# A change to a kernel

A Trainium2 kernel in Tile. Each change is traced through the code before it is run; then its result is given, and at the end why.

## The inputs

From the reference program:

~~~python
D_MODEL = 1024
BATCH = 1
SEQ = 512
DEPTH = 1
M_HEADS = 4
M_HEAD_DIM = 256
M_WIDTH = M_HEADS * M_HEAD_DIM
M_CHUNK = 64
CONV_WIDTH = 4
N_HEADS = 8
N_KV_GROUPS = 2
N_HPG = N_HEADS // N_KV_GROUPS
N_HEAD_DIM = 64
N_WIDTH = N_HEADS * N_HEAD_DIM
N_KV_WIDTH = N_KV_GROUPS * N_HEAD_DIM
CMP_BLOCK = 32
CMP_STRIDE = 16
CMP_HIDDEN = 128
SEL_BLOCK = 64
SEL_TOPK = 16
WINDOW = 512
Q_BLOCK = 128
ROPE_THETA = 500000.0
ROPE_DIM = N_HEAD_DIM // 4
NORM_EPS = 1e-6
NEG = -1e30
FORCE = 1e9
IN_SPLITS = (
    ("m_q", M_WIDTH), ("m_k", M_WIDTH), ("m_v", M_WIDTH), ("m_o", M_WIDTH), ("m_z", M_WIDTH),
    ("m_i", M_HEADS), ("m_f", M_HEADS),
    ("n_q", N_WIDTH), ("n_kc", N_KV_WIDTH), ("n_vc", N_KV_WIDTH),
    ("n_ks", N_KV_WIDTH), ("n_vs", N_KV_WIDTH), ("n_kw", N_KV_WIDTH), ("n_vw", N_KV_WIDTH),
    ("n_g", 3 * N_HEADS), ("n_z", N_WIDTH),
    ("g_a", D_MODEL), ("g_b", D_MODEL),
)
IN_WIDTH = sum(w for _, w in IN_SPLITS)
~~~

The reference program's inputs, by name, type and shape:

~~~text
x: float32 [1, 512, 1024]
positions: int32 [1, 512]
norm_g: float32 [1, 1024]
w_in: float32 [1, 1024, 8992]
conv_q_w: float32 [1, 4, 1024]
conv_q_b: float32 [1, 1024]
conv_k_w: float32 [1, 4, 1024]
conv_k_b: float32 [1, 1024]
b_igate: float32 [1, 4]
b_fgate: float32 [1, 4]
mh_norm_g: float32 [1, 1024]
cmp_pos_k: float32 [1, 32, 64]
cmp_w1_k: float32 [1, 2048, 128]
cmp_w2_k: float32 [1, 128, 64]
cmp_pos_v: float32 [1, 32, 64]
cmp_w1_v: float32 [1, 2048, 128]
cmp_w2_v: float32 [1, 128, 64]
b_nsa_gate: float32 [1, 24]
w_branch_a: float32 [1, 1024, 1024]
w_branch_b: float32 [1, 512, 1024]
w_out: float32 [1, 1024, 1024]
final_norm_g: float32 [1024]
~~~

## The kernel

This version passes the check below.

~~~python
from collections import deque
import numpy as np
import concourse.bacc as _bacc
import concourse.bass as bass
import concourse.tile as tile
from concourse import mybir
from concourse._compat import with_exitstack
from concourse.bass_utils import run_bass_kernel_spmd
F32 = mybir.dt.float32
F32R = mybir.dt.float32r
I32 = mybir.dt.int32
AF = mybir.ActivationFunctionType
OP = mybir.AluOpType
AX = mybir.AxisListType.X
T = 512
D = 1024
NT = T // 128
ND = D // 128
EPS = 1e-6
BIG = 1e30
NEGINF = -3.0e38
FILL = 4
LAG = 2
NORM_FILL = 30
MQ, MK, MV, MO, MZ, MI = 0, 1024, 2048, 3072, 4096, 5120
NQ, NKC, NVC, NKS, NVS, NKW, NVW = 5128, 5640, 5768, 5896, 6024, 6152, 6280
NG, NZ, GA, GB = 6408, 6432, 6944, 7968
NCMP = 31
CI, CTRI, CROT, CCAUS, CDM, CCM, CC01, CINV, CEND = np.cumsum(
    [0, 128, 128, 128, 512, 128, 128, 128, 8]
).tolist()
def _constants():
    c = np.zeros((128, CEND), np.float32)
    p = np.arange(128)
    c[:, CI : CI + 128] = np.eye(128)
    c[:, CTRI : CTRI + 128] = p[:, None] <= p[None, :]
    for base in (0, 64):
        for i in range(8):
            c[base + i + 8, CROT + base + i] = -1.0
            c[base + i, CROT + base + i + 8] = 1.0
    c[:, CCAUS + 384 : CCAUS + 512] = np.where(p[None, :] > p[:, None], -BIG, 0.0)
    c[:, CDM : CDM + 128] = np.where(p[:, None] > p[None, :], BIG, 0.0)
    for qb in range(NT):
        n = np.arange(32)
        ok = (16 * n[None, :] + 31 <= 128 * qb + p[:, None]) & (n[None, :] < NCMP)
        c[:, CCM + qb * 32 : CCM + qb * 32 + 32] = np.where(ok, 0.0, -BIG)
        c[:, CC01 + qb * 32 : CC01 + qb * 32 + 32] = ok
    inv = np.power(np.float32(500000.0), -np.arange(8, dtype=np.float32) * np.float32(0.125))
    c[:, CINV : CINV + 8] = inv[None, :].astype(np.float32)
    return c
@with_exitstack
def build(
    ctx, tc, x, positions, norm_g, w_in, conv_q_w, conv_q_b, conv_k_w, conv_k_b, b_igate,
    b_fgate, mh_norm_g, cmp_pos_k, cmp_w1_k, cmp_w2_k, cmp_pos_v, cmp_w1_v, cmp_w2_v,
    b_nsa_gate, w_branch_a, w_branch_b, w_out, final_norm_g, consts, out,
):
    nc = tc.nc
    pe, act, dve, pool = nc.tensor, nc.scalar, nc.vector, nc.gpsimd
    A = act.activation
    pers = ctx.enter_context(tc.tile_pool(name="pers", bufs=1))
    wp = ctx.enter_context(tc.tile_pool(name="wp", bufs=2))
    psum = ctx.enter_context(tc.tile_pool(name="psum", bufs=2, space=bass.MemoryType.PSUM))
    def bank(tag, bufs):
        return psum.tile([128, 512], F32, name=tag, tag=tag, bufs=bufs)
    PP = lambda: bank("pp", 3)
    PS = lambda: bank("ps", 2)
    PT = lambda: bank("pt", 2)
    PO = lambda: bank("po", 1)
    def f(ap):
        return ap.bitcast(F32)
    cst = pers.tile([128, CEND], F32, name="cst")
    ident = cst[:, CI : CI + 128]
    hTh = pers.tile([128, ND, T], F32R, name="hTh")
    hTl = pers.tile([128, ND, T], F32R, name="hTl")
    mhalf = pers.tile([128, 4], F32, name="mhalf")
    pool.memset(mhalf, -0.5)
    def rsqrt(pl, v, n, tag):
        r = pl.tile([128, n], F32, name=tag + "r", tag=tag + "r")
        t = pl.tile([128, n], F32, name=tag + "t", tag=tag + "t")
        pool.tensor_tensor(r, v, mhalf[:, :n], OP.pow)
        dve.tensor_tensor(t, v, r, OP.mult)
        dve.tensor_tensor(t, t, r, OP.mult)
        dve.tensor_scalar(t, t, -0.5, 1.5, OP.mult, OP.add)
        dve.tensor_tensor(r, r, t, OP.mult)
        return r
    def split(src, hi, lo, eng="a"):
        if eng == "a":
            A(hi, src, AF.Copy)
        elif eng == "p":
            pool.tensor_scalar(hi, src, 1.0, 1.0, OP.mult, OP.mult)
        else:
            dve.tensor_copy(hi, src)
        dve.tensor_tensor(lo, src, f(hi), OP.subtract)
    wv = w_in[0].rearrange("(k p) c -> p k c", p=128)
    def weights(src, eng="a"):
        nk, n = src.shape[1], src.shape[2]
        raw = wp.tile([128, nk, n], F32, name="wr", tag="wr", bufs=4)
        nc.sync.dma_start(raw, src)
        hi = wp.tile([128, nk, n], F32R, name="wh", tag="wh", bufs=3)
        lo = wp.tile([128, nk, n], F32R, name="wl", tag="wl", bufs=3)
        split(raw, hi, lo, eng)
        return hi, lo
    def wcols(c0):
        return weights(wv[:, :, c0 : c0 + 128])
    def wwide(view, c0):
        ws = [weights(view[:, k : k + 4, c0 : c0 + 256]) for k in (0, 4)]
        return (lambda k: ws[k // 4][0][:, k % 4, :]), (lambda k: ws[k // 4][1][:, k % 4, :])
    def mm3(ps, lh, ll, rh, rl, ks, start=True, stop=True):
        n = len(ks)
        for i, k in enumerate(ks):
            a, b, c, d = lh(k), ll(k), rh(k), rl(k)
            pe.matmul(ps, a, c, start=start and i == 0, stop=False)
            pe.matmul(ps, a, d, start=False, stop=False)
            pe.matmul(ps, b, c, start=False, stop=stop and i == n - 1)
    class Stream:
        def __init__(self, ahead):
            self.ahead, self.jobs, self.ready, self.cur = ahead, deque(), deque(), None
        def add(self, load, gen):
            self.jobs.append((load, gen))
        def fetch(self):
            while self.jobs and len(self.ready) < self.ahead:
                load, gen = self.jobs.popleft()
                self.ready.append((load(), gen))
        def step(self, n):
            while n:
                if self.cur is None:
                    self.fetch()
                    if not self.ready:
                        return
                    w, gen = self.ready.popleft()
                    self.cur = gen(w)
                    self.fetch()
                n -= 1
                if next(self.cur, self) is self:
                    self.cur = None
        def run(self, jobs=1):
            for _ in range(jobs):
                self.step(1)
                while self.cur is not None:
                    self.step(1)
        def drain(self):
            while self.cur is not None or self.jobs or self.ready:
                self.step(1)
    def passes(ps, lh, ll, rh, rl, nk):
        for k in range(nk):
            a, b, c, d = lh(k), ll(k), rh(k), rl(k)
            pe.matmul(ps, a, c, start=k == 0, stop=False)
            yield
            pe.matmul(ps, a, d, start=False, stop=False)
            yield
            pe.matmul(ps, b, c, start=False, stop=k == nk - 1)
            if k < nk - 1:
                yield
    def cols(c0, post, parts=1):
        def gen(w):
            ps = PP()
            n = T // parts
            for i in range(parts):
                ts = slice(i * n, i * n + n)
                yield from passes(
                    ps[:, ts], lambda k: w[0][:, k, :], lambda k: w[1][:, k, :],
                    lambda k: hTh[:, k, ts], lambda k: hTl[:, k, ts], ND,
                )
                if i < parts - 1:
                    yield
            post(ps)
        stream.add(lambda: wcols(c0), gen)
    stream = Stream(2)
    prm = pers.tile([128, 8, 11], F32, name="prm")
    cpos = pers.tile([128, 32], F32, name="cpos")
    rotR = pers.tile([128, 128], F32R, name="rotR")
    gates = pers.tile([128, NT, 24], F32, name="gates")
    li = pers.tile([128, NT, 4], F32, name="li")
    lf = pers.tile([128, NT, 4], F32, name="lf")
    ghl = pers.tile([36, T], F32R, name="ghl")
    sel = pers.tile([36, 4], F32R, name="sel")
    Fc = pers.tile([128, NT, 4], F32, name="Fc")
    cs = pers.tile([128, NT, 4], F32, name="cs")
    em = pers.tile([128, NT, 4], F32, name="em")
    nsa = tc.tile_pool(name="nsa", bufs=1)
    np_ = nsa.__enter__()
    vsw = np_.tile([128, NT, 2, 2, 2, 64], F32R, name="vsw")
    Ct = np_.tile([128, T], F32, name="Ct")
    St = np_.tile([128, T], F32, name="St")
    rp = tc.tile_pool(name="rope", bufs=2)
    rpp = rp.__enter__()
    KC = [[np_.tile([128, 2, 32], F32R, name=f"KC{g}{i}") for i in range(2)] for g in range(2)]
    VC = [np_.tile([64, 2, 2, 64], F32R, name=f"VC{g}") for g in range(2)]
    with tc.tile_pool(name="ph0", bufs=2, side="right") as p0, tc.tile_pool(
        name="small", bufs=1, side="right"
    ) as sp:
        SW = 288
        xts = [p0.tile([128, D], F32, name="xt", tag="xt", bufs=4) for _ in range(NT)]
        raw = sp.tile([128, ND, SW], F32, name="sraw")
        grow = p0.tile([1, D], F32, name="grow", bufs=1)
        act.preload_act_table_set("natural_log_exp_and_others")
        for hs in (slice(0, 512), slice(512, D)):
            nc.sync.dma_start(xts[0][:, hs], x[0, 0:128, hs])
        nc.sync.dma_start(grow, norm_g)
        nc.sync.dma_start(cst[:, :CROT], consts[:, :CROT])
        for k in (0, 4):
            ks = slice(k, k + 4)
            nc.sync.dma_start(raw[:, ks, 0:128], wv[:, ks, NVS : NVS + 128])
            nc.sync.dma_start(raw[:, ks, 128:280], wv[:, ks, NVW : NVW + 152])
            nc.sync.dma_start(raw[:, ks, 280:288], wv[:, ks, MI : MI + 8])
        for tb in range(1, NT):
            nc.sync.dma_start(xts[tb], x[0, tb * 128 : (tb + 1) * 128, :])
        one = p0.tile([1, 128], F32, name="one", bufs=1)
        pool.memset(one, 1.0)
        gB = []
        for hf in range(2):
            ps = PS()
            pe.matmul(ps, one, grow[:, hf * 512 : hf * 512 + 512], start=True, stop=True)
            gB.append(ps)
        shi = sp.tile([128, ND, SW], F32R, name="shi")
        slo = sp.tile([128, ND, SW], F32R, name="slo")
        def small_split(k):
            ks = slice(k, k + 2)
            if k % 4:
                A(shi[:, ks], raw[:, ks], AF.Copy)
            else:
                pool.tensor_scalar(shi[:, ks], raw[:, ks], 1.0, 1.0, OP.mult, OP.mult)
            eng = pool if k % 4 else dve
            eng.tensor_tensor(slo[:, ks], raw[:, ks], f(shi[:, ks]), OP.subtract)
        epst = p0.tile([128, 1], F32, name="epst", bufs=1)
        pool.memset(epst, EPS)
        ssq = p0.tile([128, NT], F32, name="ssq", bufs=1)
        rs = []
        def stats(tb):
            sq = p0.tile([128, D], F32, name="sq", tag="sq", bufs=1)
            A(sq, xts[tb], AF.Square, accum_out=ssq[:, tb : tb + 1])
            v = p0.tile([128, 1], F32, name="v", tag="v", bufs=4)
            ln = p0.tile([128, 1], F32, name="ln", tag="ln", bufs=4)
            A(ln, ssq[:, tb : tb + 1], AF.Ln, bias=epst[:, 0:1], scale=1.0 / D)
            e = pool if tb else dve
            e.tensor_scalar(v, ssq[:, tb : tb + 1], 1.0 / D, EPS, OP.mult, OP.add)
            r = p0.tile([128, 1], F32, name="r", tag="r", bufs=4)
            A(r, ln, AF.Exp, scale=-0.5)
            e.tensor_tensor(v, r, v, OP.mult)
            e.tensor_tensor(v, r, v, OP.mult)
            e.tensor_scalar(v, v, -0.5, 1.5, OP.mult, OP.add)
            e.tensor_tensor(r, r, v, OP.mult)
            rs.append(r)
        stats(0)
        small_split(0)
        small_split(2)
        for tb in range(NT):
            xt, r = xts[tb], rs[tb]
            if tb + 1 < NT:
                stats(tb + 1)
            for hf in range(2):
                hs = slice(hf * 512, hf * 512 + 512)
                dve.scalar_tensor_tensor(xt[:, hs], xt[:, hs], r[:, 0:1], gB[hf], OP.mult, OP.mult)
                ps = PT()
                for k in range(4):
                    kk = hf * 4 + k
                    pe.transpose(ps[:, k * 128 : (k + 1) * 128], xt[:, kk * 128 : (kk + 1) * 128], ident)
                ks = slice(hf * 4, hf * 4 + 4)
                ts = slice(tb * 128, (tb + 1) * 128)
                split(
                    ps.rearrange("p (k t) -> p k t", k=4), hTh[:, ks, ts], hTl[:, ks, ts]
                )
                if tb == 0 and hf == 0:
                    small_split(4)
                    small_split(6)
        cols(NKC, lambda ps: blocks(0)(ps), 2)
        cols(NVC, lambda ps: blocks(1)(ps))
        cols(NKS, lambda ps: kpost(0)(ps))
        cols(NKW, lambda ps: kpost(1)(ps))
        stream.fetch()
        gp = sp.tile([128, NT, 32], F32, name="gp")
        bif = sp.tile([128, 8], F32, name="bif")
        bng = sp.tile([128, 24], F32, name="bng")
        nc.sync.dma_start(bif[:, 0:4], b_igate[0].partition_broadcast(128))
        nc.sync.dma_start(bif[:, 4:8], b_fgate[0].partition_broadcast(128))
        nc.sync.dma_start(bng, b_nsa_gate[0].partition_broadcast(128))
        for tb in range(NT):
            ps = PP()
            mm3(
                ps[:, :SW],
                lambda k: hTh[:, k, tb * 128 : (tb + 1) * 128],
                lambda k: hTl[:, k, tb * 128 : (tb + 1) * 128],
                lambda k: shi[:, k, :], lambda k: slo[:, k, :], range(ND),
            )
            pv = ps[:, 0:256].rearrange("p (b g d) -> p b g d", b=2, g=2)
            for b in range(2):
                split(pv[:, b], vsw[:, tb, b, :, 0, :], vsw[:, tb, b, :, 1, :])
            dve.tensor_tensor(gp[:, tb, 0:24], ps[:, 256:280], bng, OP.add)
            dve.tensor_tensor(gp[:, tb, 24:32], ps[:, 280:288], bif, OP.add)
        nc.sync.dma_start(cst[:, CROT:], consts[:, CROT:])
        rows = sp.tile([11, D], F32, name="rows")
        crow = sp.tile([32, 128], F32, name="crow")
        pi = sp.tile([4, 128], I32, name="pi")
        nc.sync.dma_start(pi, positions[0].rearrange("(a b) -> a b", a=4))
        nc.sync.dma_start(crow[0:16, :], cmp_pos_k[0].rearrange("(a b) d -> a (b d)", b=2))
        nc.sync.dma_start(crow[16:32, :], cmp_pos_v[0].rearrange("(a b) d -> a (b d)", b=2))
        r0 = 0
        for a in (conv_q_w, conv_q_b, conv_k_w, conv_k_b, mh_norm_g):
            src = a[0] if len(a.shape) == 3 else a
            nc.sync.dma_start(rows[r0 : r0 + src.shape[0], :], src)
            r0 += src.shape[0]
        pool.tensor_scalar(rotR, cst[:, CROT : CROT + 128], 1.0, 1.0, OP.mult, OP.mult)
        ps = PT()
        for k in range(8):
            pe.transpose(ps[:, k * 11 : (k + 1) * 11], rows[:, k * 128 : (k + 1) * 128], ident[:11, :11])
        pe.transpose(ps[:, 96:128], crow, ident[:32, :32])
        pf = sp.tile([4, 128], F32, name="pf")
        dve.tensor_copy(pf, pi)
        pe.transpose(ps[:, 128:132], pf, ident[:4, :4])
        dve.tensor_copy(prm, ps[:, 0:88].rearrange("p (k r) -> p k r", k=8))
        dve.tensor_scalar(prm[:, :, 10], prm[:, :, 10], 0.25, None, OP.mult)
        dve.tensor_copy(cpos, ps[:, 96:128])
        posT = sp.tile([128, NT], F32, name="posT")
        dve.tensor_copy(posT, ps[:, 128:132])
        ang = sp.tile([128, 2, NT, 8], F32, name="ang")
        kk = sp.tile([128, 2, NT, 8], F32, name="kk")
        sc = sp.tile([128, 2, NT, 8], F32, name="sc")
        inv = cst[:, CINV : CINV + 8]
        for i in range(2):
            dve.tensor_tensor(
                ang[:, i], posT.unsqueeze(2).broadcast_to([128, NT, 8]),
                inv.unsqueeze(1).broadcast_to([128, NT, 8]), OP.mult,
            )
            dve.tensor_scalar(kk[:, i], ang[:, i], 1.0 / (2 * np.pi), 0.25 * i, OP.mult, OP.add)
        MAGIC = 12582912.0
        dve.tensor_scalar(kk, kk, MAGIC, -MAGIC, OP.add, OP.add)
        tp = 2 * np.pi
        c1 = np.float32(6.28125)
        c2 = np.float32(np.round((tp - float(c1)) * 2**21) / 2**21)
        c3 = np.float32(tp - float(c1) - float(c2))
        for cc in (c1, c2, c3):
            dve.scalar_tensor_tensor(ang, kk, -float(cc), ang, OP.mult, OP.add)
        dve.tensor_scalar(ang[:, 1], ang[:, 1], float(np.float32(np.pi / 2)), None, OP.add)
        dve.tensor_scalar(ang, ang, 3.1415925, -3.1415925, OP.min, OP.max)
        A(sc, ang, AF.Sin)
        cpad = sp.tile([128, NT, 2, 64], F32, name="cpad")
        spad = sp.tile([128, NT, 2, 64], F32, name="spad")
        pool.memset(cpad, 1.0)
        pool.memset(spad, 0.0)
        for g in range(2):
            for o in (0, 8):
                dve.tensor_copy(cpad[:, :, g, o : o + 8], sc[:, 1])
                dve.tensor_copy(spad[:, :, g, o : o + 8], sc[:, 0])
        for src, dst in ((cpad, Ct), (spad, St)):
            ps = PT()
            for tb in range(NT):
                pe.transpose(
                    ps[:, tb * 128 : (tb + 1) * 128], src[:, tb].rearrange("p g d -> p (g d)"), ident
                )
            A(dst, ps, AF.Copy)
        A(gates, gp[:, :, 0:24], AF.Tanh, scale=0.5)
        dve.tensor_scalar(gates, gates, 0.5, 0.5, OP.mult, OP.add)
        dve.tensor_copy(li, gp[:, :, 24:28])
        fa = sp.tile([128, NT, 4], F32, name="fa")
        fe = sp.tile([128, NT, 4], F32, name="fe")
        fz = sp.tile([128, NT, 4], F32, name="fz")
        fq = sp.tile([128, NT, 4], F32, name="fq")
        A(fa, gp[:, :, 28:32], AF.Abs)
        A(fe, fa, AF.Exp, scale=-1.0)
        dve.tensor_scalar(fz, fe, 2.0, None, OP.add)
        dve.reciprocal(fz, fz)
        dve.tensor_tensor(fz, fe, fz, OP.mult)
        dve.tensor_tensor(fq, fz, fz, OP.mult)
        dve.tensor_scalar(fa, fq, 2.0 / 17, 2.0 / 15, OP.mult, OP.add)
        for n in (13, 11, 9, 7, 5, 3, 1):
            dve.tensor_tensor(fa, fa, fq, OP.mult)
            dve.tensor_scalar(fa, fa, 2.0 / n, None, OP.add)
        dve.tensor_tensor(fz, fa, fz, OP.mult)
        dve.scalar_tensor_tensor(lf, gp[:, :, 28:32], 0.0, fz, OP.min, OP.subtract)
    ybp = ctx.enter_context(tc.tile_pool(name="ybp", bufs=1, side="right"))
    ybh = ybp.tile([128, 4, T], F32R, name="ybh")
    ybl = ybp.tile([128, 4, T], F32R, name="ybl")
    gtp = tc.tile_pool(name="gtp", bufs=1, side="right")
    gate = gtp.__enter__().tile([128, ND, T], F32, name="gate")
    for t in KC[0] + KC[1] + VC:
        pool.memset(f(t), 0.0)
    def silu2(dst, ps, pl, tag, bufs=2):
        t = pl.tile([128, T], F32, name="sl", tag=tag, bufs=bufs)
        A(t, ps, AF.Tanh, scale=0.5)
        dve.scalar_tensor_tensor(dst, t, 1.0, ps, OP.add, OP.mult)
    def gate_o(ct):
        cols(MO + ct * 128, lambda ps: A(gate[:, ct], ps, AF.Tanh, scale=0.5))
    def gate_z(ct):
        def post(ps):
            z = rpp.tile([128, T], F32, name="z", tag="z", bufs=1)
            silu2(z, ps, rpp, "slt", 1)
            dve.scalar_tensor_tensor(gate[:, ct], gate[:, ct], 1.0, z, OP.add, OP.mult)
        cols(MZ + ct * 128, post)
    def rope_a(ps):
        h = rpp.tile([128, T], F32R, name="rh", tag="rh")
        l = rpp.tile([128, T], F32R, name="rl", tag="rl")
        split(ps, h, l)
        a = rpp.tile([128, T], F32, name="ra", tag="ra")
        dve.tensor_tensor(a, ps, Ct, OP.mult)
        return h, l, a
    def rope_b(h, l, a):
        pr = PP()
        pe.matmul(pr, rotR, h, start=True, stop=False)
        pe.matmul(pr, rotR, l, start=False, stop=True)
        b = rpp.tile([128, T], F32, name="rb", tag="rb", bufs=1)
        dve.tensor_tensor(b, pr, St, OP.mult)
        dve.tensor_tensor(a, a, b, OP.add)
        return a
    cmp_pool = tc.tile_pool(name="cmp", bufs=1, side="right")
    cp = cmp_pool.__enter__()
    Xs, W1, W2, roped = [], [], [], {}
    for i, (w1, w2) in enumerate(((cmp_w1_k, cmp_w2_k), (cmp_w1_v, cmp_w2_v))):
        W1.append(cp.tile([128, 16, 128], F32, name=f"w1t{i}"))
        W2.append(cp.tile([128, 2, 64], F32, name=f"w2t{i}"))
    def blocks(i):
        def post(ps):
            w1, w2 = ((cmp_w1_k, cmp_w2_k), (cmp_w1_v, cmp_w2_v))[i]
            nc.sync.dma_start(W1[i], w1[0].rearrange("(j q) h -> q j h", q=128))
            for g in range(2):
                nc.sync.dma_start(W2[i][:, g, :], w2[0])
            Z = cp.tile([128, 2, 256], F32, name=f"Z{i}")
            for g in range(2):
                for p in range(2):
                    src = ps[g * 64 : g * 64 + 64, :].rearrange("p (u b) -> p u b", b=2)[:, :, p]
                    dst = Z[p * 64 : p * 64 + 64, g, :]
                    if p == 0:
                        A(dst, src, AF.Copy)
                    else:
                        dve.tensor_copy(dst, src)
            X = cp.tile([128, 16, 2, 32], F32, name=f"X{i}")
            pool.memset(X[:, :, :, 31:32], 0.0)
            for g in range(2):
                zz = Z[:, g, :]
                zin = bass.AP(zz.tensor, zz.offset, [zz.ap[0], [1, 16], [8, 31]])
                dve.tensor_tensor(
                    X[:, :, g, 0:31], zin,
                    cpos[:, i * 16 : i * 16 + 16].unsqueeze(2).broadcast_to([128, 16, 31]), OP.add,
                )
            Xs.append(X)
        return post
    def hidden(i):
        ph = PS()
        for j in range(16):
            pe.matmul(
                ph[:, :64], W1[i][:, j, :], Xs[i][:, j].rearrange("p g n -> p (g n)"),
                start=j == 0, stop=j == 15,
            )
        u = cp.tile([128, 64], F32, name=f"u{i}")
        u2 = cp.tile([128, 64], F32, name=f"u2{i}")
        A(u, ph[:, :64], AF.Copy)
        dve.tensor_tensor(u2, u, u, OP.mult)
        dve.tensor_scalar(u2, u2, 0.044715, 1.0, OP.mult, OP.add)
        dve.tensor_tensor(u2, u2, u, OP.mult)
        A(u2, u2, AF.Tanh, scale=float(np.sqrt(2 / np.pi)))
        dve.tensor_scalar(u2, u2, 0.5, 0.5, OP.mult, OP.add)
        dve.tensor_tensor(u, u, u2, OP.mult)
        return u
    def compress_k(hd):
        pk = PS()
        pe.matmul(pk[:, 0:64], W2[0].rearrange("p g d -> p (g d)"), hd, start=True, stop=True)
        for g in range(2):
            for hh in range(2):
                s = slice(hh * 64, hh * 64 + 64)
                split(pk[s, g * 32 : g * 32 + 32], KC[g][0][s, hh, :], KC[g][1][s, hh, :], "d")
    def compress_v(hd):
        pk = PS()
        pe.matmul(pk[:64, 0:64], hd, W2[1][:, 0, :], start=True, stop=True)
        for g in range(2):
            for hh in range(2):
                s = slice(hh * 32, hh * 32 + 32)
                split(pk[g * 32 : g * 32 + 32, 0:64], VC[g][s, hh, 0, :], VC[g][s, hh, 1, :], "d")
    KK = {}
    def keys(b, k):
        for g in range(2):
            s = slice(g * 64, g * 64 + 64)
            o = slice((1 - g) * 64, (1 - g) * 64 + 64)
            kh = np_.tile([128, T], F32R, name=f"kh{b}{g}")
            kl = np_.tile([128, T], F32R, name=f"kl{b}{g}")
            A(kh[s, :], k[s, :], AF.Copy)
            dve.tensor_tensor(kl[s, :], k[s, :], f(kh[s, :]), OP.subtract)
            A(kh[o, :], k[s, :], AF.Copy)
            dve.tensor_copy(kl[o, :], f(kl[s, :]))
            KK[b, g] = kh, kl
    heads = {}
    def queries(c):
        def post(ps):
            roped["q", c] = rope_a(ps)
        cols(NQ + c * 128, post)
    def query_heads(c):
        H, L, a = roped.pop(("q", c))
        q = rope_b(H, L, a)
        Th = []
        for hh in range(2):
            s = slice(hh * 64, hh * 64 + 64)
            o = slice((1 - hh) * 64, (1 - hh) * 64 + 64)
            t = rpp.tile([128, T], F32R, name="Th", tag=f"Th{hh}")
            A(t[s, :], q[s, :], AF.Copy)
            dve.tensor_tensor(t[o, :], q[s, :], f(t[s, :]), OP.subtract)
            Th.append(t)
        heads[c] = H, L, Th
    def kpost(b):
        def post(ps):
            roped["k", b] = rope_a(ps)
        return post
    outs = {}
    def zpath(c):
        def post(ps):
            oc = outs.pop(c)
            nz = rpp.tile([128, T], F32, name="nz", tag="z", bufs=1)
            silu2(nz, ps, rpp, "slt", 1)
            dve.scalar_tensor_tensor(oc, oc, 0.5, nz, OP.mult, OP.mult)
            split(oc, ybh[:, c, :], ybl[:, c, :])
        cols(NZ + c * 128, post)
    queries(0)
    gl_ = [(fn, ct) for ct in range(ND) for fn in (gate_o, gate_z)]
    def some(n):
        for _ in range(n):
            if gl_:
                fn, ct = gl_.pop(0)
                fn(ct)
    some(2)
    queries(1)
    some(4)
    zpath(0)
    queries(2)
    some(3)
    zpath(1)
    queries(3)
    some(4)
    zpath(2)
    some(3)
    zpath(3)
    def mgate():
        pool.memset(f(ghl), 0.0)
        pool.memset(f(sel), 0.0)
        for o in (0, 32):
            dve.tensor_copy(sel[o : o + 4, :], ident[0:4, 0:4])
        ones = np_.tile([128, 128], F32, name="ones")
        pool.memset(ones, 1.0)
        lfs = np_.tile([128, NT, 4], F32, name="lfs")
        dve.memset(lfs[:, 0], 0.0)
        for tb in range(1, NT):
            dve.tensor_tensor(lfs[:, tb], lfs[:, tb - 1], lf[:, tb - 1], OP.add)
        yield
        pg = PP()
        fl = lambda t: t.rearrange("p b h -> p (b h)")
        pe.matmul(pg[:, 0:16], cst[:, CTRI : CTRI + 128], fl(lf), start=True, stop=False)
        pe.matmul(pg[:, 0:16], ones, fl(lfs), start=False, stop=True)
        dve.tensor_copy(Fc, pg[:, 0:16].rearrange("p (b h) -> p b h", b=NT))
        dve.tensor_tensor(cs, li, Fc, OP.subtract)
        yield
        pc = PP()
        for tb in range(NT):
            pe.transpose(pc[:4, tb * 128 : tb * 128 + 128], cs[:, tb], ident)
        gx = rpp.tile([4, T], F32, name="gx", tag="rb", bufs=1)
        cT = rpp.tile([4, T], F32, name="cT", tag="z", bufs=1)
        dve.tensor_copy(cT, pc[:4, :])
        dve.tensor_tensor_scan(gx, cT, cT, 0.0, OP.max, OP.max)
        split(gx, ghl[0:4, :], ghl[32:36, :], "d")
        yield
        yield
        pm = PP()
        for tb in range(NT):
            pe.transpose(pm[:, tb * 4 : tb * 4 + 4], gx[:, tb * 128 : tb * 128 + 128], ident[:4, :4])
        dve.tensor_tensor(em, pm[:, 0:16].rearrange("p (b h) -> p b h", b=NT), Fc, OP.add)
        A(em, em, AF.Exp, scale=-1.0)
    stream.run(3)
    u0 = hidden(0)
    stream.run()
    keys(0, rope_b(*roped.pop(("k", 0))))
    u1 = hidden(1)
    stream.run()
    keys(1, rope_b(*roped.pop(("k", 1))))
    stream.step(4)
    compress_k(u0)
    query_heads(0)
    stream.step(8)
    compress_v(u1)
    cmp_pool.__exit__(None, None, None)
    ap_ = tc.tile_pool(name="att", bufs=2)
    at = ap_.__enter__()
    causal = cst[:, CCAUS : CCAUS + 512]
    POFF = [0, 128, 384, 768]
    KOFF = [0, 512, 896, 1152]
    gv = gates.rearrange("p b (h r) -> p b h r", r=3)
    cm = cst[:, CCM : CCM + 128].rearrange("p (b n) -> p b n", b=NT)
    c01 = cst[:, CC01 : CC01 + 128].rearrange("p (b n) -> p b n", b=NT)
    comp = {}
    def compressed(c):
        g = c // 2
        H, L, _ = heads[c]
        psc = PP()
        kcv = [t.rearrange("p g n -> p (g n)") for t in KC[g]]
        for qb in range(NT):
            qs = slice(qb * 128, qb * 128 + 128)
            mm3(
                psc[:, qb * 64 : qb * 64 + 64], lambda k: H[:, qs], lambda k: L[:, qs],
                lambda k: kcv[0], lambda k: kcv[1], [0],
            )
        sc = at.tile([128, NT, 2, 32], F32, name="sc", tag="sc", bufs=1)
        mx = at.tile([128, NT, 2], F32, name="mx", tag="mx")
        pscv = psc[:, 0:256].rearrange("p (b g n) -> p b g n", b=NT, g=2)
        dve.tensor_tensor(sc, pscv, cm.unsqueeze(2).broadcast_to([128, NT, 2, 32]), OP.add)
        scf = sc.rearrange("p b g n -> p (b g) n")
        mxf = mx.rearrange("p b g -> p (b g)")
        dve.tensor_reduce(mxf, scf, AX, OP.max)
        dve.tensor_tensor(scf, scf, mxf.unsqueeze(2).broadcast_to([128, 8, 32]), OP.subtract)
        A(sc, sc, AF.Exp, scale=0.125)
        dve.tensor_reduce(mxf, scf, AX, OP.add)
        dve.reciprocal(mxf, mxf)
        dve.tensor_tensor(mx, mx, gv[:, :, 2 * c : 2 * c + 2, 0], OP.mult)
        dve.tensor_tensor(scf, scf, mxf.unsqueeze(2).broadcast_to([128, 8, 32]), OP.mult)
        dve.tensor_tensor(sc, sc, c01.unsqueeze(2).broadcast_to([128, NT, 2, 32]), OP.mult)
        yield
        yield
        yield
        ptc = PP()
        for qb in range(NT):
            pe.transpose(
                ptc[:64, qb * 128 : qb * 128 + 128], sc[:, qb].rearrange("p g n -> p (g n)"), ident
            )
        pch = at.tile([64, T], F32R, name="pch", tag="pch", bufs=2)
        pcl = at.tile([64, T], F32R, name="pcl", tag="pcl", bufs=2)
        split(ptc[:64, :], pch, pcl)
        comp[c] = pch, pcl
    def score(c, hh, b, qb, P, st):
        kh, kl = KK[b, c // 2]
        n = (qb + 1) * 128
        pss = PS()
        tq = heads[c][2][hh][:, qb * 128 : qb * 128 + 128]
        pe.matmul(pss[:, :n], tq, kh[:, :n], start=True, stop=False)
        pe.matmul(pss[:, :n], tq, kl[:, :n], start=False, stop=True)
        pv = P[:, POFF[qb] : POFF[qb] + n]
        dve.tensor_tensor_reduce(
            out=pv, in0=pss[:, :n], in1=causal[:, 512 - n : 512], scale=-0.125,
            scalar=-NEGINF, op0=OP.add, op1=OP.min, accum_out=st[:, 0, qb : qb + 1],
        )
        A(pv, pv, AF.Exp, bias=st[:, 0, qb : qb + 1], scale=-1.0, accum_out=st[:, 1, qb : qb + 1])
        if qb == NT - 1:
            dve.reciprocal(st[:, 2], st[:, 1])
            dve.tensor_tensor(st[:, 2], st[:, 2], gates[:, :, (2 * c + hh) * 3 + 1 + b], OP.mult)
            for j in range(NT):
                pj = P[:, POFF[j] : POFF[j] + (j + 1) * 128]
                pool.tensor_scalar(pj, pj, st[:, 2, j : j + 1], 1.0, OP.mult, OP.mult)
    def ptrans(P, kb):
        n = 512 - kb * 128
        pt = PT()
        for qb in range(kb, NT):
            pe.transpose(
                pt[:, (qb - kb) * 128 : (qb - kb) * 128 + 128],
                P[:, POFF[qb] + kb * 128 : POFF[qb] + kb * 128 + 128], ident,
            )
        th = at.tile([128, 512], F32R, name="pth", tag="pth", bufs=3)
        tl = at.tile([128, 512], F32R, name="ptl", tag="ptl", bufs=3)
        split(pt[:, :n], th[:, :n], tl[:, :n])
        return th, tl
    def pvmul(c, b, kb, po, th, tl):
        n = 512 - kb * 128
        vl = vsw[:, kb, b, c // 2].rearrange("p h d -> p (h d)")
        pe.matmul(po[:, kb * 128 :], vl, th[:, :n], start=False, stop=False)
        pe.matmul(po[:, kb * 128 :], vl, tl[:, :n], start=False, stop=b == 1 and kb == 3)
    def collect(c, hh, po):
        s = slice(hh * 64, hh * 64 + 64)
        if hh == 0:
            outs[c] = at.tile([128, T], F32, name="oc", tag="oc")
        oc = outs[c]
        A(oc[s, :], po[64:128, :], AF.Copy)
        dve.tensor_tensor(oc[s, :], po[0:64, :], oc[s, :], OP.add)
    units = [(c, hh, b) for c in range(4) for hh in range(2) for b in range(2)]
    side = []
    def tick(n=FILL):
        stream.step(n)
        for gen in list(side):
            if next(gen, side) is side:
                side.remove(gen)
    def new_p():
        return (
            at.tile([128, 1280], F32, name="P", tag="P", bufs=2),
            at.tile([128, 3, NT], F32, name="st", tag="st", bufs=4),
        )
    side.append(compressed(0))
    cur = new_p()
    for qb in range(NT):
        score(*units[0], qb, *cur)
        tick(4)
    late = deque()
    po = None
    for i, (c, hh, b) in enumerate(units):
        nxt = new_p() if i + 1 < 16 else None
        if i % 4 == 2 and c < 3:
            query_heads(c + 1)
            side.append(compressed(c + 1))
        if i == 1:
            side.append(mgate())
        for qb in range(NT):
            if nxt:
                score(*units[i + 1], qb, *nxt)
            tick()
            if late:
                late.popleft()()
        if b == 0:
            def first(c=c, hh=hh):
                vc = VC[c // 2][:, hh].rearrange("p i d -> p (i d)")
                pe.matmul(po, vc, comp[c][0], start=True, stop=False)
                pe.matmul(po, vc, comp[c][1], start=False, stop=False)
            while late:
                late.popleft()()
            po = PO()
            first()
        for kb in range(NT):
            tt = ptrans(cur[0], kb)
            tick()
            def apply(c=c, hh=hh, b=b, kb=kb, po=po, tt=tt):
                pvmul(c, b, kb, po, *tt)
                if b == 1 and kb == 3:
                    collect(c, hh, po)
            late.append(apply)
            if len(late) > LAG:
                late.popleft()()
        cur = nxt
    while late:
        late.popleft()()
        tick(2)
    while side:
        tick(2)
    stream.drain()
    ap_.__exit__(None, None, None)
    rp.__exit__(None, None, None)
    nsa.__exit__(None, None, None)
    yap = ctx.enter_context(tc.tile_pool(name="yap", bufs=1))
    yah = yap.tile([128, ND, T], F32R, name="yah")
    yal = yap.tile([128, ND, T], F32R, name="yal")
    sgp = ctx.enter_context(tc.tile_pool(name="sgp", bufs=4))
    halves = {}
    def gate_ab(base, j):
        def post(ps):
            s = sgp.tile([128, T], F32, name="s", tag="s")
            A(s, ps, AF.Tanh, scale=0.5)
            halves[base, j] = s
        cols(base + j * 128, post)
    mlp = tc.tile_pool(name="ml", bufs=1)
    mp = mlp.__enter__()
    idr = mp.tile([128, 128], F32R, name="idr")
    dmr = mp.tile([128, 128], F32R, name="dmr")
    dve.tensor_copy(idr, ident)
    dve.tensor_copy(dmr, cst[:, CDM : CDM + 128])
    qk, vv = {}, {}
    def conv(i, h, e):
        def post(ps):
            if e == 0:
                qk[i, h] = (
                    mp.tile([128, 2, T], F32R, name=f"qkh{i}", tag=f"qkh{i}"),
                    mp.tile([128, 2, T], F32R, name=f"qkl{i}", tag=f"qkl{i}"),
                )
            hi, lo = qk[i, h]
            ct = h * 2 + e
            w = lambda j: prm[:, ct, i * 5 + j : i * 5 + j + 1]
            u = mp.tile([128, T], F32, name="u", tag="u", bufs=2)
            A(u, ps, AF.Identity, bias=w(4), scale=w(3))
            for s in (1, 2, 3):
                dve.scalar_tensor_tensor(u[:, s:], ps[:, : T - s], w(3 - s), u[:, s:], OP.mult, OP.add)
            th = mp.tile([128, T], F32, name="th", tag="th", bufs=1)
            A(th, u, AF.Tanh, scale=0.5)
            dve.scalar_tensor_tensor(u, th, 1.0, u, OP.add, OP.mult)
            split(u, hi[:, e], lo[:, e])
        cols((MQ, MK)[i] + (h * 2 + e) * 128, post)
    def values(h):
        def gen(w):
            vh = mp.tile([128, NT, 258], F32R, name="vh", tag="vh")
            vl = mp.tile([128, NT, 256], F32R, name="vl", tag="vl")
            vv[h] = vh, vl
            pool.memset(f(vh[:, :, 256:257]), 1.0)
            pool.memset(f(vh[:, :, 257:258]), 0.0)
            for tb in range(NT):
                ts = slice(tb * 128, tb * 128 + 128)
                ps = PP()
                yield from passes(
                    ps[:, :256], lambda k: hTh[:, k, ts], lambda k: hTl[:, k, ts], *w, ND
                )
                split(ps[:, :256], vh[:, tb, 0:256], vl[:, tb])
                if tb < NT - 1:
                    yield
        stream.add(lambda: wwide(wv, MV + h * 256), gen)
    for h in range(4):
        for i in range(2):
            for e in range(2):
                conv(i, h, e)
        values(h)
    gate_ab(GA, 0)
    gate_ab(GB, 0)
    gate_ab(GA, 1)
    stream.run(5)
    for h in range(4):
        (qh, ql), (kh, kl) = qk[0, h], qk[1, h]
        vh, vl = vv[h]
        pgb = PS()
        sl = sel[:, h : h + 1].broadcast_to([36, 128])
        pe.matmul(pgb, sl, ghl, start=True, stop=True)
        pgm = PS()
        pe.matmul(pgm, sl, ghl, start=True, stop=False)
        pe.matmul(pgm, idr, dmr.unsqueeze(1).broadcast_to([128, 4, 128]), start=False, stop=True)
        Dm = mp.tile([128, 1280], F32, name="Dm", tag="Dm")
        for sb in range(NT):
            o, n = KOFF[sb], 512 - sb * 128
            bias = cs[:, sb, h : h + 1]
            A(Dm[:, o : o + 128], pgm[:, sb * 128 : sb * 128 + 128], AF.Exp, bias=bias, scale=-1.0)
            if n > 128:
                A(Dm[:, o + 128 : o + n], pgb[:, (sb + 1) * 128 :], AF.Exp, bias=bias, scale=-1.0)
        Sh = mp.tile([128, 1280], F32R, name="Sh", tag="Sh")
        Sl = mp.tile([128, 1280], F32R, name="Sl", tag="Sl")
        for sb in range(NT):
            o, n = KOFF[sb], 512 - sb * 128
            pss = PS()
            ss = slice(sb * 128, sb * 128 + 128)
            mm3(
                pss[:, :n], lambda k: kh[:, k, ss], lambda k: kl[:, k, ss],
                lambda k: qh[:, k, sb * 128 :], lambda k: ql[:, k, sb * 128 :], range(2),
            )
            dv = Dm[:, o : o + n]
            dve.scalar_tensor_tensor(dv, pss[:, :n], 0.015625, dv, OP.mult, OP.mult)
            split(dv, Sh[:, o : o + n], Sl[:, o : o + n])
            stream.step(6)
        num = mp.tile([128, NT, 258], F32, name="num", tag="num")
        bs = mp.tile([128, NT, 6], F32, name="bs", tag="bs")
        mv = mp.tile([128, NT, 2], F32, name="mv", tag="mv")
        for tb in range(NT):
            po = PT()
            for sb in range(tb + 1):
                a = KOFF[sb] + (tb - sb) * 128
                lh, ll = Sh[:, a : a + 128], Sl[:, a : a + 128]
                pe.matmul(po[:, :258], lh, vh[:, sb, :], start=sb == 0, stop=False)
                pe.matmul(po[:, :256], lh, vl[:, sb, :], start=False, stop=False)
                pe.matmul(po[:, :258], ll, vh[:, sb, :], start=False, stop=sb == tb)
            A(num[:, tb], po[:, :258], AF.Copy)
            dve.bn_stats(bs[:, tb], num[:, tb, 0:256])
            dve.bn_aggr(mv[:, tb], bs[:, tb])
            stream.step(6)
        rho = mp.tile([128, NT], F32, name="rho", tag="rho")
        va = mp.tile([128, NT], F32, name="va", tag="va")
        A(rho, num[:, :, 256], AF.Abs)
        dve.tensor_tensor(rho, rho, em[:, :, h], OP.max)
        dve.reciprocal(rho, rho)
        dve.tensor_tensor(va, rho, rho, OP.mult)
        dve.tensor_tensor(va, va, mv[:, :, 1], OP.mult)
        dve.tensor_scalar(va, va, EPS, None, OP.add)
        r = rsqrt(mp, va, NT, "rl")
        dve.tensor_tensor(rho, rho, r, OP.mult)
        for tb in range(NT):
            dve.tensor_scalar(
                num[:, tb, 0:256], num[:, tb, 0:256], mv[:, tb, 0:1], rho[:, tb : tb + 1],
                OP.subtract, OP.mult,
            )
        stream.step(NORM_FILL)
        for e in range(2):
            pt = PT()
            for tb in range(NT):
                pe.transpose(
                    pt[:, tb * 128 : tb * 128 + 128], num[:, tb, e * 128 : e * 128 + 128], ident
                )
            ct = h * 2 + e
            y = mp.tile([128, T], F32, name="y", tag="u", bufs=2)
            dve.scalar_tensor_tensor(y, pt, prm[:, ct, 10:11], gate[:, ct], OP.mult, OP.mult)
            split(y, yah[:, ct], yal[:, ct])
            stream.step(6)
        while h < 3 and h + 1 not in vv:
            stream.step(1)
        if h < 3:
            stream.run()
    mlp.__exit__(None, None, None)
    gtp.__exit__(None, None, None)
    with tc.tile_pool(name="fin", bufs=1) as fp:
        meh = fp.tile([128, ND, T], F32R, name="meh")
        mel = fp.tile([128, ND, T], F32R, name="mel")
        wav = w_branch_a[0].rearrange("(k p) c -> p k c", p=128)
        wbv = w_branch_b[0].rearrange("(k p) c -> p k c", p=128)
        wov = w_out[0].rearrange("(k p) c -> p k c", p=128)
        def branch(base, j, yh, yl, nk):
            def gen(w):
                o = 0 if nk == ND else (j % 2) * 128
                ps = PP()
                yield from passes(
                    ps, lambda k: w[0][:, k, o : o + 128], lambda k: w[1][:, k, o : o + 128],
                    lambda k: yh[:, k], lambda k: yl[:, k], nk,
                )
                s = halves[base, j]
                dve.scalar_tensor_tensor(s, s, 1.0, ps, OP.add, OP.mult)
                if base == GB:
                    t = halves.pop((GA, j))
                    dve.tensor_tensor(t, t, halves.pop((GB, j)), OP.add)
                    split(t, meh[:, j], mel[:, j])
            def load():
                if nk == ND:
                    return weights(wav[:, :, j * 128 : j * 128 + 128])
                if j % 2 == 0:
                    halves["w"] = weights(wbv[:, :, j * 128 : j * 128 + 256])
                return halves["w"]
            stream.add(load, gen)
        for j in range(ND):
            if j > 1:
                gate_ab(GA, j)
            if j > 0:
                gate_ab(GB, j)
            branch(GA, j, yah, yal, ND)
            branch(GB, j, ybh, ybl, 4)
        stream.drain()
        xo = fp.tile([128, NT, D], F32, name="xo")
        nc.sync.dma_start(xo, x[0].rearrange("(b p) c -> p b c", p=128))
        fg = fp.tile([128, D], F32, name="fg")
        nc.sync.dma_start(fg, final_norm_g.partition_broadcast(128))
        tc.keep_in_program_order(act.preload_act_table_set("natural_log_exp_and_others"))
        fs = fp.tile([128, NT, 4], F32, name="fs")
        fb = fp.tile([128, NT], F32, name="fb")
        fv = fp.tile([128, NT], F32, name="fv")
        fr = fp.tile([128, NT], F32, name="fr")
        def scale_out(tb):
            part, v, r = fb[:, tb : tb + 1], fv[:, tb : tb + 1], fr[:, tb : tb + 1]
            last = fs[:, tb, 3:4]
            A(r, last, AF.Ln, bias=part, scale=1.0 / D)
            dve.scalar_tensor_tensor(v, last, 1.0 / D, part, OP.mult, OP.add)
            A(r, r, AF.Exp, scale=-0.5)
            dve.scalar_tensor_tensor(v, r, v, r, OP.mult, OP.mult)
            dve.tensor_scalar(v, v, -0.5, 1.5, OP.mult, OP.add)
            dve.tensor_tensor(r, r, v, OP.mult)
            for hf in range(2):
                hs = slice(hf * 512, hf * 512 + 512)
                if hf:
                    A(xo[:, tb, hs], xo[:, tb, hs], AF.Copy, scale=r)
                else:
                    dve.tensor_scalar(xo[:, tb, hs], xo[:, tb, hs], r, None, OP.mult)
                nc.sync.dma_start(out[0, tb * 128 : (tb + 1) * 128, hs], xo[:, tb, hs])
        for cc in range(4):
            wh, wl = wwide(wov, cc * 256)
            cs_ = slice(cc * 256, cc * 256 + 256)
            for tb in range(NT):
                ps = PP()
                ts = slice(tb * 128, tb * 128 + 128)
                mm3(
                    ps[:, :256], lambda k: meh[:, k, ts], lambda k: mel[:, k, ts],
                    wh, wl, range(ND),
                )
                xv = xo[:, tb, cs_]
                dve.scalar_tensor_tensor(xv, ps[:, :256], 0.5, xv, OP.mult, OP.add)
                jk = fp.tile([128, 256], F32, name="jk", tag="jk", bufs=2)
                A(jk, xv, AF.Square, accum_out=fs[:, tb, cc : cc + 1])
                dve.tensor_tensor(xv, xv, fg[:, cs_], OP.mult)
                if cc == 2:
                    v = fb[:, tb : tb + 1]
                    dve.tensor_reduce(v, fs[:, tb, 0:3], AX, OP.add)
                    dve.tensor_scalar(v, v, 1.0 / D, EPS, OP.mult, OP.add)
                if cc == 3:
                    scale_out(tb)
_INS = (
    "x", "positions", "norm_g", "w_in", "conv_q_w", "conv_q_b", "conv_k_w", "conv_k_b", "b_igate",
    "b_fgate", "mh_norm_g", "cmp_pos_k", "cmp_w1_k", "cmp_w2_k", "cmp_pos_v", "cmp_w1_v",
    "cmp_w2_v", "b_nsa_gate", "w_branch_a", "w_branch_b", "w_out", "final_norm_g",
)
def kernel(**inputs):
    arrays = {k: np.ascontiguousarray(np.asarray(inputs[k])) for k in _INS}
    arrays["consts"] = _constants()
    nc = _bacc.Bacc("TRN2", target_bir_lowering=False, num_devices=1)
    aps = {
        k: nc.dram_tensor(k, a.shape, mybir.dt.from_np(a.dtype), kind="ExternalInput").ap()
        for k, a in arrays.items()
    }
    out = nc.dram_tensor("out", (1, T, D), F32, kind="ExternalOutput").ap()
    with tile.TileContext(nc) as tc:
        build(tc, out=out, **aps)
    res = run_bass_kernel_spmd(nc, [arrays], core_ids=[0])
    return np.asarray(res.results[0]["out"])
~~~

## The check

Each version is built for the chip and then run in the instruction-level simulator with its race detector on. The run must end, and the outputs must be finite and agree with the reference within bounds. A version can fail by a data race, a semaphore race, a deadlock, NaN or inf, wrong values, a read of memory that it has not written, or a refusal by the build. The simulator fills memory that was never written with NaN and refuses most reads of bytes that still belong to an earlier tile. Tile gives a tile its slot at its first write; tiles of one tag take their slots in the order in which the code first writes them, while other ready work may be reordered; a deadlock over slots is found when the kernel is built.

## Change 1, to the kernel above

~~~diff
--- before.py
+++ after.py
@@ -55,7 +55,20 @@
     b_nsa_gate, w_branch_a, w_branch_b, w_out, final_norm_g, consts, out,
 ):
     nc = tc.nc
-    pe, act, dve, pool = nc.tensor, nc.scalar, nc.vector, nc.gpsimd
+    ordered = {"act", "dve"}
+    class Engine:
+        def __init__(self, eng, name):
+            self.eng, self.name = eng, name
+        def __getattr__(self, op):
+            fn = getattr(self.eng, op)
+            def call(*args, **kw):
+                ins = fn(*args, **kw)
+                if self.name in ordered:
+                    tc.keep_in_program_order(ins)
+                return ins
+            return call
+    pe, pool = nc.tensor, nc.gpsimd
+    act, dve = Engine(nc.scalar, "act"), Engine(nc.vector, "dve")
     A = act.activation
     pers = ctx.enter_context(tc.tile_pool(name="pers", bufs=1))
     wp = ctx.enter_context(tc.tile_pool(name="wp", bufs=2))
@@ -241,13 +254,27 @@
             e.tensor_scalar(v, v, -0.5, 1.5, OP.mult, OP.add)
             e.tensor_tensor(r, r, v, OP.mult)
             rs.append(r)
+        gp = sp.tile([128, NT, 32], F32, name="gp")
+        bif = sp.tile([128, 8], F32, name="bif")
+        bng = sp.tile([128, 24], F32, name="bng")
+        cols(NKC, lambda ps: blocks(0)(ps), 2)
+        cols(NVC, lambda ps: blocks(1)(ps))
+        cols(NKS, lambda ps: kpost(0)(ps))
+        cols(NKW, lambda ps: kpost(1)(ps))
+        def evacuate(tb, ps):
+            pv = ps[:, 0:256].rearrange("p (b g d) -> p b g d", b=2, g=2)
+            for b in range(2):
+                split(pv[:, b], vsw[:, tb, b, :, 0, :], vsw[:, tb, b, :, 1, :])
+            dve.tensor_tensor(gp[:, tb, 0:24], ps[:, 256:280], bng, OP.add)
+            dve.tensor_tensor(gp[:, tb, 24:32], ps[:, 280:288], bif, OP.add)
         stats(0)
         small_split(0)
         small_split(2)
+        last = None
         for tb in range(NT):
             xt, r = xts[tb], rs[tb]
-            if tb + 1 < NT:
-                stats(tb + 1)
+            ts = slice(tb * 128, (tb + 1) * 128)
+            pts = []
             for hf in range(2):
                 hs = slice(hf * 512, hf * 512 + 512)
                 dve.scalar_tensor_tensor(xt[:, hs], xt[:, hs], r[:, 0:1], gB[hf], OP.mult, OP.mult)
@@ -255,38 +282,29 @@
                 for k in range(4):
                     kk = hf * 4 + k
                     pe.transpose(ps[:, k * 128 : (k + 1) * 128], xt[:, kk * 128 : (kk + 1) * 128], ident)
+                pts.append(ps.rearrange("p (k t) -> p k t", k=4))
+            if tb + 1 < NT:
+                stats(tb + 1)
+            for hf in range(2):
                 ks = slice(hf * 4, hf * 4 + 4)
-                ts = slice(tb * 128, (tb + 1) * 128)
-                split(
-                    ps.rearrange("p (k t) -> p k t", k=4), hTh[:, ks, ts], hTl[:, ks, ts]
-                )
-                if tb == 0 and hf == 0:
-                    small_split(4)
-                    small_split(6)
-        cols(NKC, lambda ps: blocks(0)(ps), 2)
-        cols(NVC, lambda ps: blocks(1)(ps))
-        cols(NKS, lambda ps: kpost(0)(ps))
-        cols(NKW, lambda ps: kpost(1)(ps))
-        stream.fetch()
-        gp = sp.tile([128, NT, 32], F32, name="gp")
-        bif = sp.tile([128, 8], F32, name="bif")
-        bng = sp.tile([128, 24], F32, name="bng")
-        nc.sync.dma_start(bif[:, 0:4], b_igate[0].partition_broadcast(128))
-        nc.sync.dma_start(bif[:, 4:8], b_fgate[0].partition_broadcast(128))
-        nc.sync.dma_start(bng, b_nsa_gate[0].partition_broadcast(128))
-        for tb in range(NT):
-            ps = PP()
+                split(pts[hf], hTh[:, ks, ts], hTl[:, ks, ts])
+                if tb == 0:
+                    small_split(4 + 2 * hf)
+            if last is not None:
+                evacuate(tb - 1, last)
+            last = PP()
             mm3(
-                ps[:, :SW],
-                lambda k: hTh[:, k, tb * 128 : (tb + 1) * 128],
-                lambda k: hTl[:, k, tb * 128 : (tb + 1) * 128],
+                last[:, :SW], lambda k: hTh[:, k, ts], lambda k: hTl[:, k, ts],
                 lambda k: shi[:, k, :], lambda k: slo[:, k, :], range(ND),
             )
-            pv = ps[:, 0:256].rearrange("p (b g d) -> p b g d", b=2, g=2)
-            for b in range(2):
-                split(pv[:, b], vsw[:, tb, b, :, 0, :], vsw[:, tb, b, :, 1, :])
-            dve.tensor_tensor(gp[:, tb, 0:24], ps[:, 256:280], bng, OP.add)
-            dve.tensor_tensor(gp[:, tb, 24:32], ps[:, 280:288], bif, OP.add)
+            if tb == 0:
+                nc.sync.dma_start(bif[:, 0:4], b_igate[0].partition_broadcast(128))
+                nc.sync.dma_start(bif[:, 4:8], b_fgate[0].partition_broadcast(128))
+                nc.sync.dma_start(bng, b_nsa_gate[0].partition_broadcast(128))
+            if tb == 2:
+                stream.fetch()
+        evacuate(NT - 1, last)
+        ordered.clear()
         nc.sync.dma_start(cst[:, CROT:], consts[:, CROT:])
         rows = sp.tile([11, D], F32, name="rows")
         crow = sp.tile([32, 128], F32, name="crow")
~~~

### Trace

1. The diff, in order.
   - Hunk 1: `Engine` wraps `nc.scalar` and `nc.vector`. While its name is in `ordered`, each call's result goes to `tc.keep_in_program_order`. `pe` and `pool` stay bare.
   - Hunk 2: `gp`, `bif`, `bng` and the four `cols` jobs move ahead of the block loop. A new `evacuate(tb, ps)` holds the old copies into `vsw` and `gp`, and `last = None` is added.
   - Hunk 3: both transposes of a block go into `pts` (PT, 2 slots), then `stats(tb + 1)`, then both splits into `hTh`/`hTl`, with `small_split(4)` and `small_split(6)` in block 0.
   - Hunk 4: `evacuate(tb - 1, last)`, a new `PP()` tile (3 slots) and its `mm3` join the same loop. Bias DMAs go at tb=0 and `stream.fetch()` at tb=2. The tail is `evacuate(NT - 1, last)` and `ordered.clear()`.

2. The wrapper. `A = act.activation` calls `__getattr__` once and keeps the closure; `self.name in ordered` is tested at each call, so `ordered.clear()` also ends ordering for `A`. `self.eng` and `self.name` are set in `__init__`, so no recursion occurs. Positional and keyword arguments pass through, and `ins` is returned. Could the final `tc.keep_in_program_order(act.preload_act_table_set(...))` receive None? No: `call` returns `ins`, and the same method already accepts that instruction there. Whether each vector and scalar builder returns an object of the same kind is not printed; the wrapper treats them uniformly.

3. Names. `blocks` and `kpost` are defined later, but the early `cols` lambdas call them only in a post step, first reached at `stream.run(3)`. `stream` and `cols` exist by then. `stream.fetch()` calls only `load`, hence `wcols`, `weights` and `split`, all defined. `rs[tb]`: `stats(0)` fills rs[0] before the loop, and trip tb appends rs[tb+1], so trips 0, 1 and 3 find rs[0], rs[1], rs[3]. The `last` inside `scale_out` is a local there.

4. PT slots by hand. Trip 0: hf=0 takes slot 0 and hf=1 slot 1; all eight transposes need only the two scaled halves of `xt` and `ident`. Could the second tile's transposes wait on a split placed behind them in the vector order? Both slots are empty in trip 0, so no. Trip 1: pts[0] needs slot 0, released by trip 0's `A(hi)` and vector subtract, both earlier in their ordered streams than trip 1's splits. Trip 3 is the same. Every wait points backward, so no cycle arises at two slots.

5. PS and PP slots. `gB` holds both PS slots until trip 3's `scalar_tensor_tensor`; the next PS user is `hidden(0)`, after the loop. PP: `last` takes slots 0, 1, 2 in trips 0 to 2. Trip 3 needs slot 0, whose readers are `evacuate(0, last)`, issued in trip 1. `evacuate(2)` precedes trip 3's `PP()` in code, and `evacuate(3)` follows the loop. The later `ps = PP()` tiles of the stream come after these in tag order. Closed.

6. Does an ordered scalar or vector instruction wait on something produced only later? Vector, start: `stats(0)` operations, then `small_split(0)`'s subtract. That subtract waits on `pool.tensor_scalar` and the first raw DMA, which need no vector result. Scalar: Square, Ln, Exp, then the copy in `small_split(2)`, waiting on the same DMAs. In trip 0, `stats(1)` has `e = pool` and waits on x block 1, scalar results and earlier GpSimd results. `small_split(4)` uses pool then vector; `small_split(6)` uses scalar then pool. `evacuate(0)` in trip 1 waits on trip 0's `mm3`, which needs all of `shi`/`slo` (finished by trip 0's small splits) and block 0 of `hTh`/`hTl` (trip 0's splits). Tail: `evacuate(3)` waits on splits issued before it. All edges run forward in program order.

7. The fetch at tb=2 puts two weight splits into the ordered streams. Each waits on its own `nc.sync` DMA into `wr` (2 of 4 slots), with `wh`/`wl` at 2 of 3 slots. Those transfers have no earlier tile to release and need nothing from trip 3. Trip 3's vector work may be delayed, not blocked.

8. First reads of moved data. Is `bng` or `bif` read before being loaded? The DMAs sit in trip 0; `evacuate(0)` is traced in trip 1, so the read-after-write dependency is recorded. Tile generates the semaphores. `gp[:, tb, 0:24]` and `24:32` cover all 32 columns over four blocks (1, 2, then 3 in the tail). `vsw[:, tb, b, :, 0 or 1, :]` is likewise complete.

9. In-place `xt`. `stats(tb + 1)` squares `xts[tb+1]` in trip tb; the scaling overwrites that tile in trip tb+1. The raw values are read first, and each block's statistics still come from unscaled x. `sq` has one slot, written only by ScalarE in order.

10. Accumulation and banks. Each `last` starts with `start` at k=0 and covers 288 columns, 1152 bytes, inside one 2 KiB bank. The Trainium skill's PSUM page says a first matmul clears written bits over its whole bank and quadrants; no second group is open in that bank, since each `PP()` is a separate padded bank. Transposes write other banks. Evacuating one bank while matmuls fill another is the separation that page asks for.

11. Operands and space. No operand changes engine: GpSimd still reads only SBUF, and `evacuate` is the old code with the same slices. `gp`, `bif`, `bng` are the same tiles in `sp`, merely created earlier, so pool sizes do not change. Arithmetic order within each sum is unchanged, and the stream job order stays NKC, NVC, NKS, NKW, then queries.

12. Weighing. Data flow and values are those of the earlier version; only ordering is new. The riskiest access is `evacuate(tb - 1, last)` inside the ordered streams, waiting on a matmul group, and it closes because that group's inputs are all produced by the previous trip's splits. The remaining doubt is whether every builder's return value suits `keep_in_program_order`. The forecast is a pass.

Verdict before the run: it passes the check (chance of passing: 87 in 100).

### Result

The version passed the check.

## Why change 1 passed

A near version read memory that it had not written, or went out of bounds:

~~~text
RuntimeError: Attempt to read data for sbuf tensor bng_134 (id: 43) accessed memory that's uninitialized
~~~

From that version to this one:

~~~diff
--- before.py
+++ after.py
@@ -298,9 +298,10 @@
                 lambda k: shi[:, k, :], lambda k: slo[:, k, :], range(ND),
             )
-            if tb == 2:
-                stream.fetch()
+            if tb == 0:
                 nc.sync.dma_start(bif[:, 0:4], b_igate[0].partition_broadcast(128))
                 nc.sync.dma_start(bif[:, 4:8], b_fgate[0].partition_broadcast(128))
                 nc.sync.dma_start(bng, b_nsa_gate[0].partition_broadcast(128))
+            if tb == 2:
+                stream.fetch()
         evacuate(NT - 1, last)
         ordered.clear()
~~~

The easiest place to break was the early `evacuate`. Before the change, `bif` and `bng` were loaded ahead of the loop that adds them. Now `evacuate(0, last)` is called in trip 1, and `dve.tensor_tensor(gp[:, tb, 0:24], ps[:, 256:280], bng, OP.add)` reads `bng` there. The line that keeps this right is `if tb == 0:` around the three bias DMAs: they are traced in trip 0, before that read, so Tile makes the read wait for them.

The near version had the same DMAs under `if tb == 2:`, after the `evacuate(tb - 1, last)` of that trip. Both `evacuate(0)` in trip 1 and `evacuate(1)` in trip 2 were therefore traced before any write to `bng`. The message says `bng_134` was read uninitialized; the first such read in code order is the one in `evacuate(0)`, where the `bng` add precedes the `bif` add, which fits a message that names `bng`.

The deciding rule comes from the code and Tile's tracking: dependencies follow traced order, so a later write only waits for the earlier read and cannot feed it. Slots and the ordered streams close too: each wait in the pinned scalar and vector order reaches back to work traced earlier.

On a chip. No chip run of this version is shown, and a pass in the simulator leaves that open.

The trace in hindsight. The forecast was right. Step 8 decided it: DMAs in trip 0, first `bng` read in trip 1.

False words:
- Step 1, "Hunk 4": the diff has three hunks.
- Step 6, "the first raw DMA": columns 0:288 of those `raw` slices are filled by three DMAs.
- Step 8, "(1, 2, then 3 in the tail)": blocks 0, 1, 2 are evacuated in trips 1, 2, 3, and block 3 in the tail.
- Step 12, "inputs are all produced by the previous trip's splits": only `hTh`/`hTl` are; `shi`/`slo` come from the small splits before the loop and in trip 0, as step 6 had it.

The result settles the open doubt of steps 2 and 12 over what builders return to `keep_in_program_order`.

To carry over. When a consumer is moved earlier into a software-pipelined loop, find the trip of its first call and check that every operand it reads, small bias tiles included, has its load traced before that call.
